# A change to a kernel

A Trainium2 kernel in raw Bass. Each change is traced through the code before it is run; then its result is given, and at the end why.

## The inputs

From the reference program:

~~~python
D_MODEL = 1024
BATCH = 1
SEQ = 512
DEPTH = 1
ATTN_HEADS = 8
ATTN_KV_HEADS = 2
ATTN_HEAD_DIM = 64
Q_PER_KV = ATTN_HEADS // ATTN_KV_HEADS
WINDOW = 128
ATTN_BLOCK = WINDOW
ATTN_WIDTH = ATTN_HEADS * ATTN_HEAD_DIM
KV_WIDTH = ATTN_KV_HEADS * ATTN_HEAD_DIM
HGRN_HEADS = 4
HGRN_KEY_DIM = 128
HGRN_VAL_DIM = 128
HGRN_WIDTH = HGRN_HEADS * HGRN_VAL_DIM
HGRN_KEY_WIDTH = HGRN_HEADS * HGRN_KEY_DIM
HGRN_CHUNK = 32
MIX_WIDTH = ATTN_WIDTH + HGRN_WIDTH
IN_SPLITS = [ATTN_WIDTH, KV_WIDTH, KV_WIDTH, HGRN_KEY_WIDTH, HGRN_KEY_WIDTH, HGRN_WIDTH, HGRN_WIDTH]
IN_WIDTH = sum(IN_SPLITS)
N_GROUPS = 4
EXPERTS_PER_GROUP = 8
N_EXPERTS = N_GROUPS * EXPERTS_PER_GROUP
TOP_K = 2
EXPERT_FF = D_MODEL // 4
NORM_EPS = 1e-6
NEG_INF = -1e30
CTX_LEN = 256
GRID_W = 64
SGU_WIDTH = 1024
SGU_GROUPS = 8
SGU_GROUP_DIM = SGU_WIDTH // SGU_GROUPS
CHUNK = 128
TINY_DIM = 64
ATTN_BLOCK_2 = 128
ROPE_BASE = 10000.0
NA_HEADS = 16
NA_HEAD_DIM = 32
NA_WIDTH = NA_HEADS * NA_HEAD_DIM
def setup_inputs(seed=0):
    out = dict(first_inputs(seed))
    for name, value in second_inputs(seed + 1).items():
        if name != "x":
            out[name + "_2"] = value
    return out
def setup_inputs(seed=0):
    import zlib
    import numpy as np
    out = dict(_drawn_inputs(seed))
    spreads = {}
    factors = {'ln1_pre': 2.955,
     'ln1_post': 3.207,
     'ln2_post': 13.303,
     'attn_out_norm': 3.31,
     'hgrn_lb': 8.0,
     'hgrn_out_norm': 3.701,
     'b_router_group': 8.0,
     'b_router_expert': 3.698,
     'b_in_2': 15.474,
     'sgu_ln_b_2': 82.647,
     'na_rpb_2': 29.793,
     'attn_sinks': 8.0,
     'ctx_2': 25.84,
     'b_ada_2': 3.023,
     'sgu_ln_g_2': 9.554,
     'sgu_b_s_2': 9.303,
     'c_ctx_2': 6.795,
     'tiny_w_o_2': 3.37,
     'b_router_2': 3.001}
    for name, (base, spread) in spreads.items():
        noise = np.random.default_rng([zlib.crc32(name.encode()), seed]).standard_normal(out[name].shape)
        drawn = base * np.exp(spread * noise) if base else spread * noise
        out[name] = __import__('jax').numpy.asarray(drawn.astype(out[name].dtype))
    for name, factor in factors.items():
        out[name] = (out[name] * factor).astype(out[name].dtype)
    return out
~~~

## The kernel

This version passes the check below. Parts that the changes do not touch are left out, as marked.

~~~python
import concourse.bass as bass
from concourse import mybir
from contextlib import ExitStack
F32 = mybir.dt.float32
F32R = mybir.dt.float32r
BF16 = mybir.dt.bfloat16
I32 = mybir.dt.int32
U32 = mybir.dt.uint32
ALU = mybir.AluOpType
ACT = mybir.ActivationFunctionType
AXX = mybir.AxisListType.X
EPS = 1e-6
# ... lines 13 to 86 left out
def build(nc, a, out):
    ctx = ExitStack()
    with ctx:
# ... lines 90 to 2498 left out
        NG = 16
# ... lines 2500 to 2527 left out
        def pool_na(pool, w):
            nb = a["nabias"].rearrange("h q n -> q h n")
            for n in range(NG):
# ... lines 2531 to 2538 left out
                    for k in range(8):
                        j0 = 64 * (7 - k) + 32 * s
                        dst = cut(NBUF[n % 2][at_:at_ + nq, :], 4)
                        pool.dma_start(dst, nb[q0:q0 + nq, 4 * c:4 * c + 4, j0:j0 + 512]).then_inc(*na.up(f"nb{n % 2}", "nb", n, s, k, by=16))
                        at_ += nq
        def pe_scores(pe, w, n):
            c, m = n // 4, n % 4
            bs = [banks.turn(na, ("s", n, r), ("e2", n, r), NS_) for r in range(4)]
            for b in bs:
                for f in b.free:
                    w.wait_ge(*f)
            for r in range(4):
                rs = slice(32 * r, 32 * r + 32)
                if m < MIXED:
                    pe.matmul(bs[r].ap[:, 0:256], queries(rs, c, m), strip(NK[rs, c, :], m),
                              start=True, stop=True, tile_position=(32 * r, 0))
                else:
                    for s in range(2):
                        pe.matmul(bs[r].ap[64 * s:64 * s + 64, 0:256], queries(rs, c, m, s),
                                  strip(NK[rs, c, :], 2 * s), start=True, stop=True, tile_position=(32 * r, 64 * s))
            for r in range(4):
                rs = slice(32 * r, 32 * r + 32)
                if m < MIXED:
                    z = pe.matmul(bs[r].ap[:, 256:512], queries(rs, c, m), NKC[rs, c, :],
                                  start=True, stop=True, tile_position=(32 * r, 0))
                else:
                    for s in range(2):
                        z = pe.matmul(bs[r].ap[64 * s:64 * s + 64, 256:512], queries(rs, c, m, s),
                                      NKC[rs, c, :], start=True, stop=True, tile_position=(32 * r, 64 * s))
                z.then_inc(*na.up("pe", "s", n, r))
        def pe_turns(pe, w, n, rs):
            for r in rs:
                b = banks.turn(na, ("t", n, r), ("pt", n, r), NT_)
                for f in b.free:
                    w.wait_ge(*f)
                w.wait_ge(*na.to("p", n, r))
                for k in range(4):
                    z = pe.transpose(b.ap[:, k * 128:(k + 1) * 128], P8[4 * (n % 2) + r][:, k * 128:(k + 1) * 128], ident)
                z.then_inc(*na.up("pe", "t", n, r))
        def pe_values(pe, w, n):
            c, m = n // 4, n % 4
            b = banks.turn(na, ("o", c), ("ob", c), NO_) if m == 0 else banks.of(na, "o", c)
            if m == 0:
                for f in b.free:
                    w.wait_ge(*f)
            w.wait_ge(*na.to("pt", n, 3))
            w.wait_ge(*na.to("v", 5))
            w.wait_ge(*w2.to("cvout", 14))
            for k in range(4):
                for s in range(2 if m == MIXED and k < 2 else 1):
                    for r in range(4):
                        cs = slice(128 * c + 32 * r, 128 * c + 32 * r + 32)
                        o, pt = b.ap[32 * r:32 * r + 32, :], PT8[4 * (n % 2) + r][:, 128 * k:128 * k + 128]
                        v = NVC[:, k % 2, cs]
                        if m < MIXED:
                            o, pt = natural(o, m), cut(pt, 8)
                            v = V6[STRIP[m] + k][:, cs] if k < 2 else v
                        elif k < 2:
                            o, pt, v = natural(o, m, s), cut(pt[:, 64 * s:64 * s + 64], 8), V6[2 * s + k][:, cs]
                        else:
                            o, pt = both_halves(o), pt.rearrange("p (s k x) -> p s k x", s=2, k=8)
                        z = pe.matmul(o, v, pt, start=k == 0 and s == 0, stop=k == 3, skip_group_check=True,
                                      tile_position=(0, 32 * r))
            z.then_inc(*na.up("pe", "o", n))
        def pe_value_rows(pe, w, gs):
            for g in gs:
                b = banks.turn(na, ("vt", g), ("v", g), NT_)
                for f in b.free:
                    w.wait_ge(*f)
                w.wait_ge(*w2.to("out", 14, 1))
                for c in range(4):
                    z = pe.transpose(b.ap[:, c * 128:(c + 1) * 128], VT[:, c, 128 * g:128 * g + 128], ident)
                z.then_inc(*na.up("pe", "vt", g))
        def pe_na(pe, w):
            NS_[:], NT_[:], NO_[:], NG_[:] = [0, 1, 2, 3], [4, 5], [6], [7]
            w.wait_ge(*w2.to("ckout", 12, 1))
            w.wait_ge(*w2.to("cvout", 14))
            w.wait_ge(*w2.to("out", 12, 1))
            for n in range(NG + 1):
                if n < NG:
# ... lines 2619 to 2639 stand in the diff
        def pe_part(pe, w, n):
            b_, j, step = part(n)
            i, js = 15 + b_, slice(j * 128, (j + 1) * 128)
            if step < 2:
                q = step
                wh, wl = (cut(v, 4) for v in W2S[q])
                b = banks.of(w2, "f", i, j) if q else banks.turn(w2, ("f", i, j), ("out", i, j), NG_)
                if q == 0:
                    for f in b.free:
                        w.wait_ge(*f)
                w.wait_ge(*w2.to("lo", i, q))
                pairs = []
                for k in range(4):
                    pairs += three((wh[:, k, js], wl[:, k, js]), (HP2[0][4 * q + k], HP2[1][4 * q + k]))
                pe_mm(pe, pairs, b.ap, q == 0, q == 1, True).then_inc(*w2.up("pe", "mm" if j else "mm0", i, q))
            else:
                half = step - 2
                s = ring.of(w2, "up", "a", b_)
                wa = cut(s.ap, 8)
                b = banks.of(w2, "ua", b_, j) if half else banks.turn(w2, ("ua", b_, j), ("ma", b_, j), NG_)
                if half == 0:
                    for f in b.free:
                        w.wait_ge(*f)
                w.wait_ge(*s.landed)
                w.wait_ge(*sg.to("oa", 7))
                pe_mm(pe, [(wa[:, k, js], UT[:, k, :]) for k in range(4 * half, 4 * half + 4)], b.ap, half == 0, half == 1, True
                      ).then_inc(*w2.up("pe", *(("up", "a", b_, j) if half else ("up0", b_, j))))
        def act_gate_a(act, w, n):
            b_, j, step = part(n)
            i, c = 15 + b_, 2 * b_ + j
            if step == 1:
                w.wait_ge(*w2.to("mm" if j else "mm0", i, 1))
                w.wait_ge(*ld.to("spill"))
                w.wait_ge(*w2.to("halved"))
                act.activation(MA[:, c, :], banks.of(w2, "f", i, j).ap, ACT.Tanh, scale=0.5, bias=HB8[:, c:c + 1]).then_inc(
                    *w2.up("act", "out", i, j))
        def act_split(act, w, n):
            b_, j, step = part(n)
            if j and step < 2:
                act_hi(act, w, w2, 16 + b_, step, W2S, 2048)
        def dve_gate_a(dve, w, n):
            b_, j, step = part(n)
            c = 2 * b_ + j
            if step == 3:
                w.wait_ge(*w2.to("out", 15 + b_, j))
                w.wait_ge(*w2.to("up", "a", b_, j))
                dve.scalar_tensor_tensor(MA[:, c, :], MA[:, c, :], 1.0, banks.of(w2, "ua", b_, j).ap, ALU.add, ALU.mult).then_inc(
                    *w2.up("dve", "ma", b_, j))
        def dve_split_rest(dve, w, n):
            b_, j, step = part(n)
            if j and step in (1, 2):
                dve_lo(dve, w, w2, 16 + b_, step - 1, W2S, 2048)
        def act_context(act, w, n, r):
            w.wait_ge(*na.to("s", n, r))
            w.wait_ge(*na.to("e1", n, r))
            act.activation(P8[4 * (n % 2) + r][:, 256:512], banks.of(na, "s", n, r).ap[:, 256:512], ACT.Copy, scale=-RS).then_inc(
                *na.up("act", "e2", n, r))
        def act_exponent(act, w, n, r):
            P, st = P8[4 * (n % 2) + r], stN[n % 2]
            w.wait_ge(*na.to("low", n, r))
            act.activation(P, P, ACT.Exp, bias=st[0][:, r:r + 1], scale=-1.0, accum_out=st[1][:, r:r + 1]).then_inc(
                *na.up("act", "exp", n, r))
        def act_turned(act, w, n, r):
            w.wait_ge(*na.to("t", n, r))
            if n >= 2:
                w.wait_ge(*na.to("o", n - 2))
            act.activation(PT8[4 * (n % 2) + r], banks.of(na, "t", n, r).ap, ACT.Copy).then_inc(*na.up("act", "pt", n, r))
        def act_values(act, w, c):
            w.wait_ge(*na.to("o", 4 * c + 3))
            w.wait_ge(*w2.to("vbout"))
            act.activation(OBT[:, c, :], banks.of(na, "o", c).ap, ACT.Identity, bias=VB[:, c:c + 1]).then_inc(*na.up("act", "ob", c))
        def act_na(act, w):
            w.wait_ge(*w2.to("ctx", 14))
            for n in range(NG + 1):
                if n:
                    act_gate_a(act, w, 2 * n - 1)
                for r in range(4 if n < NG else 0):
                    act_context(act, w, n, r)
                if n:
                    act_split(act, w, 2 * n - 1)
                if n >= 2 and (n - 2) % 4 == 3:
                    act_values(act, w, (n - 2) // 4)
                for r in range(4):
                    if n:
                        act_turned(act, w, n - 1, r)
                    if r and n < NG:
                        act_exponent(act, w, n, r - 1)
                if n < NG:
# ... lines 2728 to 2750 left out
        def dve_na(dve, w):
            dve.tensor_scalar(HB8, binc[:, 16:24], 0.5, None, ALU.mult).then_inc(*w2.up("dve", "halved"))
            for n in range(NG):
# ... lines 2754 to 2770 left out
            dve_gate_a(dve, w, 2 * NG - 1)
# ... lines 2772 to 2798 left out
        def dve_gates(dve, w):
            for i in range(4):
                if i < 3:
                    dve_lo2(dve, w, 20 + i)
                for j in range(2):
# ... lines 2804 to 2809 left out
                    w.wait_ge(*na.to("o", NG - 1))
# ... lines 2811 to 2857 left out
        def dve_v2(dve, w):
            w.wait_ge(*na.to("e1", NG - 1, 3))
# ... lines 2860 to 3232 left out
~~~

## The check

Each version is built for the chip and then run in the instruction-level simulator with its race detector on. The run must end, and the outputs must be finite and agree with the reference within bounds. A version can fail by a data race, a semaphore race, a deadlock, NaN or inf, wrong values, a read of memory that it has not written, or a refusal by the build. The simulator fills memory that was never written with NaN and refuses most reads of bytes that still belong to an earlier tile. The race detector takes semaphore waits and drains, with what follows from them, as order. Queue order serves between TensorE's matmuls and transposes, except in the row-tile case below; on another engine it does not order a compute instruction's write after an earlier compute instruction's read, whatever the distance. It also counts as data races, when nothing orders them, two engines on one PSUM bank and 32-partition quadrant, reads included; two matmuls from different row tiles of one tiling mode into one bank and quadrant; and two Pool instructions in which different Q7 cores both read or both write the same 16 partitions, the cores being counted from each operand's start partition. A wait on an engine's compute instruction covers its earlier compute instructions. Most reads of SBUF or PSUM bytes last written under another tensor's name are refused, padding included.

## Change 1, to the kernel above

~~~diff
--- before.py
+++ after.py
@@ -2619,21 +2619,19 @@
                     pe_scores(pe, w, n)
                 if n == 0:
                     pe_value_rows(pe, w, (0, 1, 2, 3))
+                if n < NG:
+                    pe_part(pe, w, 2 * n)
                 if n >= 2:
                     pe_values(pe, w, n - 2)
-                if n:
-                    pe_turns(pe, w, n - 1, (0, 1))
                 if n < NG:
-                    pe_part(pe, w, 2 * n)
+                    pe_part(pe, w, 2 * n + 1)
                 else:
                     for q in range(2):
                         pe_feat(pe, w, w2, 19, q, (0, 1), W2S, HP2, order=NS_).then_inc(*w2.up("pe", "mm", 19, q))
                 if n:
-                    pe_turns(pe, w, n - 1, (2, 3))
+                    pe_turns(pe, w, n - 1, (0, 1, 2, 3))
                 else:
                     pe_value_rows(pe, w, (4, 5))
-                if n < NG:
-                    pe_part(pe, w, 2 * n + 1)
             pe_values(pe, w, NG - 1)
         def part(n):
             return n // 8, n // 4 % 2, n % 4
~~~

### Trace

1. Hunks in order, all in `pe_na`'s loop.
 - `pe_part(2n)` moves ahead of `pe_values(n-2)`: bank 7 (`NG_`), W2S/HP2 or the ring slot and UT, semaphore family w2.
 - `pe_turns(n-1,(0,1))` leaves its early place: banks 4 and 5 (`NT_`), P8, na.
 - `pe_part(2n+1)` takes the old place of `pe_part(2n)`; the `pe_feat` branch keeps its else.
 - The late turns become `(0,1,2,3)`. At n=0 `pe_value_rows(4,5)` now follows part 1.
 - The trailing `pe_part(2n+1)` goes.

2. Does any count or bank rotation shift? The PE increments on na stay s(n), vt, o(n-2), t(n-1,0..3); those on w2 stay part 2n, part 2n+1, then feat at n=16. `banks.turn` draws on `NT_` remain vt0..3, vt4, vt5, t(0,0).. and those on `NG_` follow part order. No label gets another number or bank, so the increments behind each wait are the same.

3. First trips. n=0: scores(0), vt0..3, part 0, part 1, vt4, vt5. Part 1 has step 1, reuses bank 7 by `banks.of`, and waits `lo(15,1)` explicitly. n=1: scores(1), part 2, part 3, turns(0). Part 2 is step 2; its bank waits for `out(15,0)`, released by `act_gate_a(1)`. That stands first in ACT's trip 1, behind ACT's trip 0, which has no `act_turned`. UT and the ring slot have waits inside `pe_part`.

4. Does a middle trip close a cycle through ACT? Take n=5: part 10 is step 2 and needs `act_gate_a(9)`, at the head of ACT trip 5. ACT must finish trip 4: `act_turned(3,r)` needs turns(3), issued in PE trip 4, and o(1), issued in PE trip 3. Its exponents need `low(4,r)`, built from scores(4). No item needs turns(4), which PE now issues after part 11. Generally the ACT gate for 2n-1 precedes every `act_turned(n-1,r)`.

5. Values now follow part 2n. `pe_values(n-2)` needs `pt(n-2,3)`, made in ACT trip n-1 from turns(n-2) of PE trip n-1. `act_values` in ACT trip n-1 needs o(n-3), from PE trip n-1. Neither points forward to PE trip n.

6. Can DVE block part 2n at step 0? Take n=4: part 8 needs bank 7 released by `ma` of part 7, from `dve_gate_a(7)`. `dve_na` loops n to 15 and calls `dve_gate_a(dve, w, 2 * NG - 1)` afterwards, so the call is consistent with 2n-1 in trip n. Its exact place is in left-out lines. A cycle needs DVE to reach, before the gate, a wait on exp(n,0): `act_exponent(n,0)` stands behind `act_turned(n-1,1)`, hence behind turns(n-1,1), now later than part 2n. Waits on later exponents would already cycle in the old order. The printed lines show no such wait before the gate; this remains the open risk.

7. Part 2n+1 formerly followed turns(2,3). For n=4, part 9 waits `lo(16,1)`, from `dve_split_rest(6)`. The last such part, 30, must be served inside the DVE loop or the left-out tail; the argument 2n at n=15 fits, which puts part 6 in DVE trip 3. Even at the end of that trip it can only need turns(2), from PE trip 3. Step 3 parts wait on the ring and UT only.

8. Last trip, n=16: o(14), then feat(19), then turns(15). Feat waits for `NS_` banks, released by e2(15,r), and for W2S splits reaching block 19. ACT contexts of trip 15 stand before turned(14), so e2 does not need turns(15). `pe_values(15)` still ends the queue.

9. Does anyone lose a covering order? A wait on part 2n+1 no longer covers turns(n-1), nor part 2n values(n-2). P8 is rewritten two trips later: s(n+1) still follows turns(n-1) on PE, and MATMULs complete in program order by the Trainium skill's TensorE page. PT8 reuse has its own `o(n-2)` wait. `dve_gates` waits o(15), which covers all turns.

10. PSUM collisions: the PSUM page asks for ordering per bank and quadrant. Scores hold 0..3, turns 4 and 5, values 6, parts 7; every entry still waits on `b.free`. Row-tiled scores have no new neighbour in their banks: part 2n writes bank 7.

11. Weighing: counts, banks and cover survive. The riskiest new access is part 2n's claim of bank 7 before turns(n-1); `act_gate_a(act, w, 2 * n - 1)` at the head of ACT's trip closes the ACT half, and the DVE half rests on the unseen place of the gate. The forecast is a pass, with deadlock as the likeliest alternative.

Verdict before the run: it passes the check (chance of passing: 83 in 100).

### Result

The version passed the check. It also gave the right result on a Trainium2 chip.

## Why change 1 passed

A near version deadlocked:

~~~text
DeadlockException: Deadlock detected!
simulate(): machine quiescent with 26 timeline(s) still parked — deadlock:
  core 0 I-13630: parked on SemWait { wait: SyncWait { sync_type: semaphore, id: 177, ant_name: Some("na_pe"), wait_mode: sem_ge_imm, wait_value: Some(54), wait_reg: None }, receive_overhead_ns: 8 }
  core 0 I-16513: parked on SemWait { wait: SyncWait { sync_type: semaphore, id: 179, ant_name: Some("na_act"), wait_mode: sem_ge_imm, wait_value: Some(64), wait_reg: None }, receive_overhead_ns: 7 }
[cut]
~~~

From that version to this one:

~~~diff
--- before.py
+++ after.py
@@ -2622,4 +2622,7 @@
                 if n < NG:
                     pe_part(pe, w, 2 * n)
+                if n >= 2:
+                    pe_values(pe, w, n - 2)
+                if n < NG:
                     pe_part(pe, w, 2 * n + 1)
                 else:
@@ -2630,6 +2633,4 @@
                 else:
                     pe_value_rows(pe, w, (4, 5))
-                if n >= 2:
-                    pe_values(pe, w, n - 2)
             pe_values(pe, w, NG - 1)
         def part(n):
~~~

`act_values(act, w, (n - 2) // 4)` stands before trip n's `act_turned` calls and waits `na.to("o", 4 * c + 3)`. The third group of transposes in `pe_turns(n - 1, ...)` needs one of the two banks in `NT_` back, and `("pt", n, r)`, issued by `act_turned`, frees it. So `pe_values(pe, w, n - 2)` must precede the third of the four turns. In this version it does, between the two parts; the code's wait order is the deciding rule.

The near version called it after the turns. The first trip with both waits is n=5, c=0. The PE's na increments are 10 in trip 0, 8 in trip 1 and 9 in each of trips 2 to 4, so 45; scores(5) make 49, turns(4) 53, o(3) 54. The message's `na_pe` wait for 54 fits ACT parked on o(3), behind turns(4,2), which needs pt(4,0), queued behind that same ACT wait. The `na_act` wait for 64 is likely a follower: counting one left-out exp per trip, 64 is exp(5,0) and pt(4,0) is 62. The PE's own park is not among the printed lines; the two-bank rotation in `banks.turn` is not printed either.

The trace in hindsight. The forecast was right. Step 5 came nearest: it places the pt and o dependencies across trips, but never tests `act_values` of the same trip against the two-bank turns, the one cycle the near run shows. Step 11 ranks bank 7 riskiest instead; that is the miss. Steps 6 and 7 rested on left-out DVE lines; the passing run settles in the simulator that no wait before `dve_gate_a` or `dve_split_rest` closes a cycle here. It likewise settles that the feat call ahead of turns(15) in step 8 does not deadlock.

To carry over. When matmul groups are reordered on one queue, check each consumer engine's wait within the same trip: a result it waits for before freeing a rotating bank must be issued before the work that needs that bank.
